# A change to a kernel

A Trainium2 kernel in raw Bass. Each change is traced through the code before it is run; then its result is given, and at the end why.

## The inputs

From the reference program:

~~~python
D_MODEL = 1024
BATCH = 1
SEQ = 512
DEPTH = 2
MEM_LEN = 256
D_FF = 2816
CONV_CH = 256
CONV_W = 31
SC_CH = 256
SC_W = 3
N_HEADS = 8
HEAD_DIM = 64
ATT_W = N_HEADS * HEAD_DIM
IDX_HEADS = 4
IDX_DIM = 64
TOPK_MAX = 256
Q_BLOCK = 128
ROPE_THETA = 10000.0
XA_HEADS = 4
XA_DIM = D_MODEL // XA_HEADS
MIX_W = CONV_CH + SC_CH + ATT_W
SPLIT_SIZES = (CONV_CH, CONV_CH,
               SC_CH, SC_CH, SC_CH,
               ATT_W, ATT_W, ATT_W,
               IDX_HEADS * IDX_DIM, IDX_DIM, IDX_HEADS)
N_IN = sum(SPLIT_SIZES)
SPLIT_POINTS = tuple(int(v) for v in np.cumsum(SPLIT_SIZES)[:-1])
IDX_SCALE = (IDX_HEADS ** -0.5) * (IDX_DIM ** -0.5)
RET_HEADS = 4
RET_QK_DIM = 64
RET_V_DIM = 128
RET_CHUNK = 128
DIFF_HEADS = 4
DIFF_HEAD_DIM = 64
DIFF_V_DIM = 2 * DIFF_HEAD_DIM
FFN_HIDDEN = ((int(math.ceil(8 * D_MODEL / 3)) + 255) // 256) * 256
NORM_EPS = 1e-6
RET_Q_W = RET_HEADS * RET_QK_DIM
RET_V_W = RET_HEADS * RET_V_DIM
DIFF_V_W = DIFF_HEADS * DIFF_V_DIM
def setup_inputs(seed=0):
    out = dict(first_inputs(seed))
    for name, value in second_inputs(seed + 1).items():
        if name != "x":
            out[name + "_2"] = value
    return out
def setup_inputs(seed=0):
    import zlib
    import numpy as np
    out = dict(_drawn_inputs(seed))
    spreads = {}
    factors = {'ffn1_norm': 3.291,
     'conf_ln_g': 4.903,
     'conf_ln_b': 4.841,
     'xa_norm': 8.0,
     'mem_norm': 8.0,
     'ffn2_norm': 5.337,
     'final_norm': 3.314,
     'ret_norm_2': 17.005,
     'diff_norm_2': 12.894,
     'ffn_norm_2': 2.979,
     'final_norm_2': 8.119}
    for name, (base, spread) in spreads.items():
        noise = np.random.default_rng([zlib.crc32(name.encode()), seed]).standard_normal(out[name].shape)
        drawn = base * np.exp(spread * noise) if base else spread * noise
        out[name] = __import__('jax').numpy.asarray(drawn.astype(out[name].dtype))
    for name, factor in factors.items():
        out[name] = (out[name] * factor).astype(out[name].dtype)
    return out
~~~

## The kernel

This version passes the check below. Parts that the changes do not touch are left out, as marked.

~~~python
import math
from contextlib import ExitStack, contextmanager
import numpy as np
import concourse.bass as bass
from concourse import mybir
F32 = mybir.dt.float32
F32R = mybir.dt.float32r
I32 = mybir.dt.int32
ACT = mybir.ActivationFunctionType
ALU = mybir.AluOpType
AX_X = mybir.AxisListType.X
P = 128
S = 512
D = 1024
F = 2816
KT = D // P
NQ = S // P
MEM = 256
RING = 4
CH = KT * P
BIG = 1e30
TAKEN = -3e38
EPS = 1e-6
LN_EPS = 1e-5
TAPS, SC_TAPS = 31, 3
TOPK = 128
ROUNDS = TOPK // 8
PAD, SC_PAD = TAPS - 1, SC_TAPS - 1
MADE, ADDED = 2 * TAPS, 2 * TAPS - 2
LOG_GAMMA = [math.log(1.0 - 2.0 ** (-5 - h)) for h in range(4)]
SLOPE = [2.0 ** (-8.0 * (h + 1) / 4) for h in range(4)]
LAM_INIT = [0.8 - 0.6 * math.exp(-0.3 * m) for m in range(2)]
TWO_PI = (6.28125, 0.0019350051879882812, 2 * math.pi - 6.28125 - 0.0019350051879882812)
ROUND = 1.5 * 2 ** 23
C_ID, C_ONE, C_ROT, C_DIST, C_NEG, C_DEC, C_BIG, C_INV = 0, 128, 256, 384, 896, 1408, 1920, 2048
C_N = C_INV + 1
G_FFN1, G_FINAL, G_MIX, G_XA, G_MEM, G_FFN2, G_ATTN2, G_FINAL2, G_FFNN2 = 0, 16, 24, 40, 56, 72, 88, 104, 112
G_DW, G_DWB = 128, 252
G_JOINT = 280
G_LNG, G_LNB, G_SC, G_RET, G_DIF = 256, 260, 264, 276, 278
G_N = 3 * P
# ... lines 42 to 45 left out
C_AV, C_AG, C_BG, C_CG, C_BH, C_Q, C_K, C_V = 3, 5, 7, 9, 11, 13, 17, 21
IN2 = [12, 16, 20, 21, 13, 17, 22, 23, 14, 18, 0, 2, 15, 19, 4, 5, 1, 3, 6, 7, 8, 9, 10, 11]
D_Q, D_K, D_V = [0, 4, 8, 12], [1, 5, 9, 13], [2, 6]
R_Q, R_K, R_V, R_G = [10, 16], [11, 17], [14, 18], 20
VALUES2 = [c + e for c in D_V + R_V for e in range(2)]
ITEM0 = 4
R_SLOTS = [12, 13, 14, 15, 18, 19, 20, 21]
R_HEADS = {16: (0, 1), 22: (2, 3)}
R_BACK = {20: (0, 1)}
F_GROUPS = [(0, 8), (8, 8), (16, 6)]
F_TILES = F // P
N_FFN = 2 * F_TILES + KT * len(F_GROUPS)
O_MIX = N_FFN
O_OUT = O_MIX + len(IN1)
O_WQ = O_OUT + 8
O_KV = O_WQ + 8
O_WO = O_KV + 16
# ... lines 63 to 68 left out
FREE = -1
L2_AT = [2 * N_L1, 2 * N_L1 + N_L2]
assert all((n + c) % RING < 3 for n in L2_AT for c in D_V + R_V)
LAG = 3
ROPES, SCORES1, TRANS1, PV1, PVMM1 = 11, 32, 48, 12, 8
TAP_STEPS = range(7, 24)
def taps_at(c):
    n = len(TAP_STEPS)
    return range((c - TAP_STEPS[0]) * MADE // n, (c - TAP_STEPS[0] + 1) * MADE // n) if c in TAP_STEPS else range(0)
ROUNDS_AT = [0] * 3 + [2, 2, 1, 3, 3, 4, 3, 3, 3] + [2] * 9 + [2, 1, 1]
LATE_ROUNDS = [0, 1, 1]
assert sum(ROUNDS_AT) + sum(LATE_ROUNDS) == 3 * ROUNDS
def rounds_before(p):
    return sum(ROUNDS_AT[:p])
WTILES = [0, 128, 384, 768]
def constants():
    c = np.zeros((P, C_N), np.float32)
    p = np.arange(P)[:, None]
    m = np.arange(S)[None, :]
    c[:, C_ID:C_ID + P] = np.eye(P)
    for j in range(P):
        c[j + 32 if j % 64 < 32 else j - 32, C_ROT + j] = -1.0 if j % 64 < 32 else 1.0
    dist = 384 + p - m
    c[:, C_DIST:C_DIST + S] = dist
    c[:, C_NEG:C_NEG + S] = np.where(dist >= 0, 0.0, -BIG)
    c[:, C_DEC:C_DEC + S] = np.where(m - p >= 0, m - p, 1e9)
    c[:, C_BIG:C_BIG + P] = np.where(np.arange(P)[None, :] <= p, 0.0, BIG)
    inv = (10000.0 ** (-np.arange(0, 64, 2) / 64)).astype(np.float32)
    c[:, C_INV] = inv[np.arange(P) % 32]
    c[:, C_ONE:C_ONE + P] = 1.0
    return c
class At:
    def __init__(self, base, i=0):
        self.base, self.i = base, i
        self.slot, self.no, self.turn = base % RING, base + 4 * i, base // RING + i
    def plus(self, c):
        return At(self.base + c, self.i)
def swapped(n, c):
    return c if (n - c % 2) % RING < 3 else c ^ 1
class Chain:
    def __init__(self, sem):
        self.sem, self.base, self.k = sem, 0, 0
    def done(self, eng, ins):
        ins.then_inc(self.sem, 1)
        self.k += 1
        eng.wait_ge(self.sem, self.base + self.k)
    @contextmanager
    def loop(self, eng, start, end, per):
        base, k = self.base, self.k
        with eng.Fori(start, end) as i:
            self.base = base + (i - start) * per
            yield i
            assert self.k == k + per, f"per should be {self.k - k}"
        self.base, self.k = base, k + per * (end - start)
def two_blocks(nc, A, out):
    ctx = ExitStack()
    with ctx:
        def sb(name, shape, dt=F32):
            return ctx.enter_context(nc.sbuf_tensor(name, shape, dt))
        def sem(name):
            return ctx.enter_context(nc.semaphore(name))
# ... lines 130 to 138 left out
        with ExitStack() as operands:
            u_hi, u_lo, h_hi, h_lo = (
                operands.enter_context(nc.sbuf_tensor(n, [P, KT * S], F32R)) for n in ("u_hi", "u_lo", "h_hi", "h_lo"))
        spare = sb("spare", [P, 4 * KT * S])
        U_HI, U_LO, H_HI = 0, KT, 2 * KT
        bank = [ctx.enter_context(nc.psum_tensor(f"bank{i}", [P, S], F32)) for i in range(8)]
        def from_slot(n):
            return [bank[(n + i) % RING] for i in range(RING)] + bank[RING:]
        def two_slots(w, p, k):
            slots = slice(p.slot, p.slot + 2) if p.slot < 3 else slice(0, RING, 3)
            return w[:, slots, k * P:(k + 1) * P]
        def block_at(p, t, banks=None):
            o = banks[t // 2] if banks else bank[(p.slot + t // 2) % RING]
            return o[:, t % 2 * 2 * P:t % 2 * 2 * P + 2 * P]
        def view(at, n):
            return mem[:, at:at + n]
        def tile(t, k, n=1):
            if isinstance(k, int):
                return t[:, k * S:(k + n) * S]
            return t[:, bass.ds(k * S, n * S)]
        def col(k):
            return par[:, k:k + 1] if isinstance(k, int) else par[:, bass.ds(k, 1)]
        def f32(ap):
            return ap.bitcast(F32)
# ... lines 163 to 165 left out
        y_buf = [view(13572, S), view(14084, S)]
        square, diag = y_buf
        rope_t = view(14596, S)
        sumsq = rope_t
        conv = [view(15108, S), view(15620, S)]
        gate_t, tanh_t, up_t = view(0, S), view(S, S), view(2 * S, S)
        pair_s = [[tile(spare, U_HI + 2 * b + i) for i in range(2)] for b in range(4)]
        px = [tile(spare, U_HI + 4 + i)[:, 0:MEM] for i in range(4)]
        q_t, k_t, v_t = view(0, 2048), view(2048, 2048), view(4096, 2048)
        work = [view(6144 + WTILES[t], P * (t + 1)) for t in range(NQ)]
        pt = [[view(7424 + 1664 * i, 2048) for i in range(2)],
              [spare[:, U_LO * S + 1664 * i:U_LO * S + 1664 * i + 2048] for i in range(2)]]
        q_idx = [view(7424 + S * h, S) for h in range(2)]
        a_pad = [view(9472 + (PAD + S) * i, PAD + S) for i in range(2)]
        k_idx = view(10556, S)
        tap_t = [tile(spare, H_HI + 6 + i) for i in (0, 1, KT, KT + 1)]
        rot_c, rot_s, rstd_2 = (tile(spare, H_HI + i) for i in (4, 5, KT + 4))
        relu_t = [view(8448 + S * i, S) for i in range(2)]
        c_pad = [view(11520 + (SC_PAD + S) * i, SC_PAD + S) for i in range(2)]
        b_gate = [view(12548 + S * i, S) for i in range(2)]
        yb_t = [view(10752, S), b_gate[0]]
        qx = view(0, 4096)
        km, vm = view(4096, 2048), view(6144, 2048)
        mem_in = view(8192, 2048)
        ptx = [view(10240 + 1024 * i, 1024) for i in range(2)]
        dq_t, dk_t, dv_t = view(0, 1024), view(1024, 1024), view(2048, 2048)
# ... lines 192 to 213 left out
        var, inv = small[:, 24:28], small[:, 28:32]
# ... lines 215 to 224 left out
        D_BANK = ((4, 5), (0, 1))
        V_BANK = (7, 4)
        R_BANK = (6, 5)
        I_BANK = (4, 5, 6, 7)
        S_BANK, T_BANK = (4, 5, 3), (6, 7)
# ... lines 230 to 234 left out
        rounded = sem("rounded")
        split = sem("split")
        tiles = sem("tiles")
        taken = sem("taken")
        u_rounded, u_ready = sem("u_rounded"), sem("u_ready")
        sq_sum = sem("sq_sum")
        stat_mm, stat_var, stat_inv, stat_diag, stat_bc, rstd_set = (
            sem(n) for n in ("stat_mm", "stat_var", "stat_inv", "stat_diag", "stat_bc", "rstd_set"))
        x_set, x_tr = sem("x_set"), sem("x_tr")
        par_tr, par_set, tab_set, pool_set = sem("par_tr"), sem("par_set"), sem("tab_set"), sem("pool_set")
        tab_sin = sem("tab_sin")
        f_tanh, f_prod, f_rounded, f_ready = sem("f_tanh"), sem("f_prod"), sem("f_rounded"), sem("f_ready")
        rot_mm, roped = sem("rot_mm"), sem("roped")
        k_low = sem("k_low")
        wi_tr, wi_set = sem("wi_tr"), sem("wi_set")
        idx_mm, idx_relu, idx_add = sem("idx_mm"), sem("idx_relu"), sem("idx_add")
        pads, a_tanh, a_glu = sem("pads"), sem("a_tanh"), sem("a_glu")
        tap_made, tap_added = sem("tap_made"), sem("tap_added")
        y_made, y_rounded, y_ready = sem("y_made"), sem("y_rounded"), sem("y_ready")
        v_mm, v_set = sem("v_mm"), sem("v_set")
        ln_mean, ln_cent, ln_sq, ln_mm, ln_v, ln_i, ln_d, ln_bc, ln_y, ln_z, ln_t = (
            sem(n) for n in ("ln_mean", "ln_cent", "ln_sq", "ln_mm", "ln_v", "ln_i", "ln_d", "ln_bc", "ln_y", "ln_z", "ln_t"))
        masked = sem("masked")
        s_mm, s_min, p_exp, p_norm, t_mm, t_set, pv_mm = (
            sem(n) for n in ("s_mm", "s_min", "p_exp", "p_norm", "t_mm", "t_set", "pv_mm"))
# ... lines 260 to 269 left out
        W = {n: A[n].rearrange("l (k p) n -> l p k n", p=P) for n in (
# ... lines 271 to 274 left out
        def _(sp_e):
            def load(p, w, l, k0, kn, c, width=P):
                sp_e.wait_ge(split, p.no + 1)
                dst = raw[:, p.slot, 0:kn * P].rearrange("p (k n) -> p k n", n=P)[:, :, 0:width]
                cols = slice(c, c + width) if isinstance(c, int) else bass.ds(c, width)
                sp_e.dma_start(dst, w[l, :, k0:k0 + kn, cols]).then_inc(raw_in[p.slot], 16)
            def load_ffn(n, l, gate, up, down, ahead=0):
                for f0, fn in F_GROUPS:
                    with sp_e.Fori(0 if f0 else ahead, fn // 2) as i:
                        for j in range(4):
                            load(At(n + j, i), W[up if j % 2 else gate], l, 0, KT, (i * 2 + (f0 + j // 2)) * P)
                    n = n + 2 * fn
                    with sp_e.Fori(0, 2) as i:
                        for j in range(4):
                            load(At(n + j, i), W[down], l, f0, fn, (i * 4 + j) * P)
                    n = n + 8
            def load_plain(n, l, name, chunks, first=0, values=False):
                with sp_e.Fori(0, chunks // 4) as i:
                    for j in range(4):
                        load(At(n + j, i), W[name], l, 0, KT, (i * 4 + (first + (swapped(n + j, j) if values else j))) * P)
# ... lines 295 to 319 left out
            for l in range(2):
                n = L1_AT[l]
                load_ffn(n, l, "ffn1_w_gate", "ffn1_w_up", "ffn1_w_down", ahead=1 - l)
                for c in range(N_IN1):
                    first, width = IN1[c if c < C_V else C_V + swapped(n + O_MIX + c, c - C_V)]
                    load(At(n + O_MIX + c), W["w_in"], l, 0, KT, first, width)
                    if c == 9:
                        sp_e.wait_ge(roped, ROPES * l + 1)
                        sp_e.dma_start(k_idx[64:P, :], k_idx[0:64, :]).then_inc(k_low, 16)
                load_plain(n + O_OUT, l, "w_out", 8)
# ... lines 330 to 348 left out
        def _(pe):
            mm = nc.tensor.matmul
            def chunk(p, rhs_hi, rhs_lo, kn=KT, last=None, n=S, ks=None, order=None, to=None, after=None):
                order = order or range(kn)
                ks = ks or order
# ... lines 354 to 371 left out
            def stat(q):
                pe.wait_ge(sq_sum, 8 * q)
                for t in range(NQ):
                    ins = mm(bank[7][:, t:t + 1], sumsq[:, t * P:(t + 1) * P], one, start=True, stop=True)
                if q == 8:
                    for t in range(NQ):
                        ins = mm(bank[7][:, NQ + t:NQ + t + 1], j_sum[:, t * P:(t + 1) * P], one, start=True, stop=True)
                ins.then_inc(stat_mm, 1)
            def spread(q):
                pe.wait_ge(stat_diag, q + 1)
                mm(bank[7][:, :], ones, diag, start=True, stop=True).then_inc(stat_bc, 1)
            def first_two(p, q, j, **kw):
                last = (u_ready, 8 * q + 8)
                if j == 0:
                    pe.wait_ge(u_ready, 8 * q + 6)
                chunk(p, u_hi, u_lo, last=last if j == 0 else None)
                if j == 0 and q and q != 8:
                    stat(q)
                if j == 1 and q and q != 8:
                    spread(q)
            def result_transpose(k):
                pe.wait_ge(z_rounded, k + 1)
                if k >= 2:
                    pe.wait_ge(x_set, 16 + k - 1)
                for t in range(NQ):
                    ins = nc.tensor.transpose(bank[4 + k % 2][:, t * P:(t + 1) * P], z_in[:, k * S + t * P:k * S + (t + 1) * P], ident)
                ins.then_inc(x_tr, 1)
# ... lines 399 to 432 left out
            def plain(at, chunks, hi, lo, n=S, last=None):
                if last is not None:
                    pe.wait_ge(last[0], last[1] - 2)
                    for j in range(4):
                        chunk(At(at + j), hi, lo, n=n, last=last if j == 0 else None)
                with pe.Fori(0 if last is None else 1, chunks // 4) as i:
                    for j in range(4):
                        chunk(At(at + j, i), hi, lo, n=n)
            def rotate(r0, r, n, src, rows=P):
                pe.wait_ge(taken, n + RING + 1)
                if r >= 2:
                    pe.wait_ge(roped, r0 + r - 1)
                mm(bank[R_BANK[r % 2]][0:rows, :], rot[0:rows, 0:rows], src[0:rows, :], start=True, stop=True).then_inc(rot_mm, 1)
            def transposes(e, src, blocks, to, width=P):
                for j in range(blocks):
                    ins = nc.tensor.transpose(bank[to][:, j * P:(j + 1) * P], src[:, j * P:(j + 1) * P], ident)
                ins.then_inc(e, 1)
            def values(p, hi, lo, blocks, outs, last, n=S, after=None):
# ... lines 451 to 456 left out
                for t, o in zip(blocks, outs):
# ... lines 458 to 464 left out
                    elif t == 1:
                        ins.then_inc(v_mm, 1)
            def values_half(n, c, hi, lo, to=None, after=None):
                p, blocks = At(n - c % 2), (2, 3) if c % 2 else (0, 1)
                values(p, hi, lo, blocks, [block_at(p, t, to) for t in blocks], NQ - 1, after=after)
# ... lines 470 to 480 left out
            for l in range(2):
                L = L1_AT[l]
# ... lines 483 to 485 left out
                for c in range(N_IN1):
# ... lines 487 to 489 left out
                        chunk(At(n0 + c), u_hi, u_lo)
                    else:
                        values_half(n0 + c, c - C_V, u_hi, u_lo)
                    p = c - 1
                    if p == 1:
                        rotate(r0, 0, n0, y_buf[0], 64)
                        for t in range(NQ):
                            ins = nc.tensor.transpose(bank[7][:, 4 * t:4 * t + 4], y_buf[0][64:68, t * P:(t + 1) * P],
                                                      const[64:68, C_ID + 64:C_ID + 68])
                        ins.then_inc(wi_tr, 1)
                    if 1 <= p < 3:
                        rotate(r0, p, n0 + p, y_buf[p % 2])
                    if C_Q <= p < C_V:
                        rotate(r0, 3 + p - C_Q, n0 + p, y_buf[p % 2])
                    if p == 3:
                        pe.wait_ge(roped, r0 + 3)
                        pe.wait_ge(k_low, 16 * (l + 1))
                    if 3 <= p < 6:
                        for i in range(4 * p - 12, 4 * p - 8):
                            t, h = 1 + i // 4, i % 4
                            rows = slice(64 * (h % 2), 64 * (h % 2) + 64)
                            if i >= 4:
                                pe.wait_ge(idx_relu, 12 * l + i - 3)
                            mm(bank[I_BANK[i % 4]][:, 0:P * (t + 1)], q_idx[h // 2][rows, t * P:(t + 1) * P],
                               k_idx[rows, 0:P * (t + 1)], start=True, stop=True).then_inc(idx_mm, 1)
                s0, t0 = SCORES1 * l, TRANS1 * l
                pe.wait_ge(roped, r0 + ROPES)
                pe.wait_ge(taken, n0 + N_IN1 + RING)
                pe.wait_ge(v_set, 10 * l + 6)
                def pv_pair(c):
                    pe.wait_ge(t_set, t0 + 8 * c + 8)
                    if c:
                        pe.wait_ge(o_ready, PV1 * l + c)
                    for j in range(NQ):
                        for e in range(2):
                            at = j * S + 64 * (2 * c + e)
                            ins = mm(turned[2][64 * e:64 * e + 64, j * P:S], v_t[:, at:at + 64],
                                     pt[c % 2][e][:, j * S:j * 3 * P + S], start=j == 0, stop=j == NQ - 1)
                    ins.then_inc(pv_mm, 1)
# ... lines 529 to 584 left out
                s0, t0 = SCORES1 * l + 16, TRANS1 * l + 32
                pe.wait_ge(taken, n0 + 8 + RING)
                pe.wait_ge(v_set, 10 * l + 10)
                for i in range(16 + LAG + 2):
# ... lines 589 to 614 left out
            for l in range(2):
                L = L2_AT[l]
# ... lines 617 to 620 left out
                def free_bank(c):
                    if c < 12:
                        return None
                    if c in (R_V[0] + 2, R_V[1] + 2):
                        pe.wait_ge(v_set, v0 + 8 + 3 * R_V.index(c - 2))
                        return FREE
                    return L + (c - 4 if c < 14 else c - 2)
                def blocks_of(c):
                    pe.wait_ge(taken, L + c + RING + 1)
                def d_scores(i):
                    h, t = divmod(i, NQ)
                    if t == 0:
                        blocks_of(D_K[h])
                    if i:
                        pe.wait_ge(s_min, s0 + i)
                    at = h % 2 * S
                    for j in range(2):
                        rows = slice(64 * j, 64 * j + 64)
                        ins = mm(bank[4 + j][:, 0:P * (t + 1)], dq_t[rows, at + t * P:at + (t + 1) * P],
                                 dk_t[rows, at:at + P * (t + 1)], start=True, stop=True)
                    ins.then_inc(s_mm, 1)
                def d_transposes(i):
                    pe.wait_ge(p_norm, s0 + i + 1)
                    if i:
                        pe.wait_ge(t_set, t0 + i)
                    if i == 0:
                        blocks_of(4)
                    if i >= 6 and i % 4 == 2:
                        pe.wait_ge(o_ready, o0 + (i - 6) // 4 + 1)
                    transposes(t_mm, d_s[i % 4][0], i % 4 + 1, 6)
# ... lines 651 to 664 left out
                def d_back(h):
                    pe.wait_ge(d_scaled, 4 * l + h + 1)
                    pe.wait_ge(t_set, t0 + min(4 * h + 6, 16))
                    transposes(d_tr, d_z, NQ, 6)
# ... lines 669 to 681 left out
                def r_values(h):
                    e, x_ = divmod(h, 2)
                    pe.wait_ge(r_dec, 8 * l + 4 * e + 4)
                    blocks_of(R_V[e] + 1)
                    pe.wait_ge(v_set, v0 + 6 + 3 * (e + 1))
                    for t in range(NQ):
                        for j in range(t + 1):
                            ins = mm(r_bank[x_][:, t * P:(t + 1) * P], sd[x_][j][:, (t - j) * P:(t - j + 1) * P],
                                     rv_t[:, j * S + h * P:j * S + (h + 1) * P], start=j == 0, stop=j == t)
                    ins.then_inc(rpv_mm, 1)
                def r_back(h):
                    pe.wait_ge(r_scaled, 4 * l + h + 1)
                    pe.wait_ge(s_min, s0 + 16)
                    if h >= 2:
                        pe.wait_ge(r_out, 4 * l + h - 1)
                    transposes(r_tr, r_z[h % 2], NQ, 4 + h % 2)
# ... lines 698 to 733 left out
                def some(c, ks):
                    chunk(At(n0 + c), h_hi, h_lo, ks=ks, order=order)
# ... lines 736 to 759 left out
        def _(act):
            a = nc.scalar.activation
            chain = Chain(chain_a)
            def round_weights(p, ahead=RING):
                act.wait_ge(raw_in[p.slot], (p.turn + (1 + ahead // 4)) * 16)
                if ahead:
                    act.wait_ge(tiles, p.no + 1)
                a(w_hi[:, p.slot, :], raw[:, p.slot, :], ACT.Copy).then_inc(rounded, 1)
            def finish(q, k, gain):
                a(tile(u_hi, k), tile(x, k), ACT.Copy, scale=col(gain)).then_inc(u_rounded, 1)
            def keep_rstd(q):
                act.wait_ge(stat_bc, q + 1)
                a(rstd[:, :], bank[7][:, :], ACT.Copy).then_inc(rstd_set, 1)
            def step(p, more=True):
                if more:
                    round_weights(p)
            def ffn(n, q, f, gain, more=True, joint=False):
                for g, (f0, fn) in enumerate(F_GROUPS):
                    def pair(p, f_at, h_at):
                        step(p)
                        act.wait_ge(taken, p.no + RING + 1)
                        a(tanh_t, gate_t, ACT.Tanh, scale=0.5).then_inc(f_tanh, 1)
                        step(p.plus(1))
                        act.wait_ge(f_prod, F_TILES * f + f_at + 1)
                        a(tile(h_hi, h_at), gate_t, ACT.Copy).then_inc(f_rounded, 1)
# ... lines 785 to 799 left out
                    def down(p, k, more):
                        step(p, more)
                        if end:
                            act.wait_ge(taken, p.no + RING + 1)
                            finish(q + 1, k, gain + k)
                        if end and joint:
                            a(tile(j_sq, k), tile(x, k), ACT.Square, scale=col(G_FINAL + k)).then_inc(j_squared, 1)
# ... lines 807 to 816 left out
            def plain_finish(n, q, gain):
                with act.Fori(0, 2) as i:
                    for j in range(4):
                        step(At(n + j, i))
                        act.wait_ge(taken, At(n + j, i).no + RING + 1)
                        finish(q, i * 4 + j, i * 4 + (gain + j))
            def values_stored(v0, n, c, dst, scales, to=None, more=True):
                p = At(n - c % 2)
                if c % 2:
                    act.wait_ge(tiles, p.no + 2)
                else:
                    act.wait_ge(v_mm, v0 + c // 2 + 1)
                for t in (2,) if c % 2 else (0, 1):
                    at = t * S + c // 2 * 2 * P
                    a(dst[:, at:at + 2 * P], block_at(p, t, to), ACT.Copy, scale=scales[:, t:t + 1]).then_inc(v_set, 1)
                if c % 2 and more:
                    step(p)
                    step(p.plus(1))
# ... lines 835 to 854 left out
            for l in range(2):
                L = L1_AT[l]
# ... lines 857 to 859 left out
                for c in range(N_IN1):
                    if c < C_V:
                        step(At(n0 + c))
                    if c == 1:
                        keep_rstd(q)
                    p = c - 1
                    if 3 <= p < 6:
                        for i in range(4 * p - 12, 4 * p - 8):
                            act.wait_ge(idx_mm, 12 * l + i + 1)
                            if i >= 2:
                                act.wait_ge(idx_add, 12 * l + i - 1)
                            n = P * (i // 4 + 2)
                            a(relu_t[i % 2][:, 0:n], bank[I_BANK[i % 4]][:, 0:n], ACT.Relu).then_inc(idx_relu, 1)
                    if c in (C_AG, C_AG + 1):
                        act.wait_ge(taken, n0 + c + RING + 1)
                        a(y_buf[c % 2], y_buf[c % 2], ACT.Tanh, scale=0.5).then_inc(a_tanh, 1)
                    for n in taps_at(c):
                        i, j = n % 2, n // 2
                        if n < 2:
                            act.wait_ge(a_glu, 4 * l + i + 1)
                        if n >= 6:
                            act.wait_ge(tap_added, ADDED * l + n - 5)
                        w, src = col(G_DW + 2 * (TAPS * l + j) + i), a_pad[i][:, j:j + S]
                        if j == 0:
                            ins = a(conv[i], src, ACT.Identity, scale=w, bias=col(G_DWB + 2 * l + i))
                        else:
# ... lines 886 to 890 left out
                for i in range(16 + LAG + 3):
# ... lines 892 to 915 left out
                    if i in (10, 11):
# ... lines 917 to 920 left out
                        act.wait_ge(ln_z, 2 * l + c + 1)
                        a(y_buf[c], conv[c], ACT.Tanh, scale=0.5).then_inc(ln_t, 1)
                    if i in (12, 13):
                        c = i - 12
# ... lines 925 to 975 left out
            for l in range(2):
                L = L2_AT[l]
# ... lines 978 to 981 left out
                def decays(e):
                    if e:
                        act.wait_ge(r_dec, 8 * l + 4)
                    for x_ in range(2):
                        a(decay_t[x_], const[:, C_DEC:C_DEC + S], ACT.Exp, scale=LOG_GAMMA[2 * e + x_]).then_inc(dec_set, 1)
                def squares(src, junk, sums, e):
                    for t in range(NQ):
                        ins = a(junk[:, t * P:(t + 1) * P], src[:, t * P:(t + 1) * P], ACT.Square, accum_out=sums[:, t:t + 1])
                    ins.then_inc(e, 1)
                def scale_tokens(dst, src, by, e):
                    for t in range(NQ):
                        ins = a(dst[:, t * P:(t + 1) * P], src[:, t * P:(t + 1) * P], ACT.Copy, scale=by[:, t:t + 1])
                    ins.then_inc(e, 1)
                def d_copy(i):
                    act.wait_ge(t_mm, t0 + i + 1)
                    if i >= 4:
                        act.wait_ge(pv_mm, pv0 + i - 3)
                    a(d_pt[i % 4], bank[6][:, 0:P * (i % 4 + 1)], ACT.Copy).then_inc(t_set, 1)
                def d_exp(i):
                    act.wait_ge(s_min, s0 + i + 1)
                    for j in range(2):
                        p_ = d_s[i % 4][j]
                        ins = a(p_, p_, ACT.Exp, bias=neg_max[2 * (i % 4) + j], scale=-1.0, accum_out=row_sum[2 * (i % 4) + j])
                    ins.then_inc(p_exp, 1)
                def r_scale(h):
                    act.wait_ge(r_inv_set, 2 * l + h // 2 + 1)
                    scale_tokens(r_z[h % 2], turned[2 + h % 2], r_var[:, 4 * h:4 * h + 4], r_scaled)
                def r_copy(h):
                    act.wait_ge(r_tr, 4 * l + h + 1)
                    a(z_t[h], bank[4 + h % 2][:, :], ACT.Copy, scale=col(G_RET + l)).then_inc(r_out, 1)
                def r_round(h):
                    act.wait_ge(r_gated, 4 * l + h + 1)
                    a(tile(h_hi, h), z_t[h], ACT.Copy).then_inc(r_rounded, 1)
# ... lines 1015 to 1073 left out
            for t in range(2):
                yt = y_out[:, t * D:(t + 1) * D]
                a(yt, yt, ACT.Copy, scale=inv[:, t:t + 1]).then_inc(y_scaled[t], 1)
        @block.vector
        def _(v):
            tt, ts, stt = nc.vector.tensor_tensor, nc.vector.tensor_scalar, nc.vector.scalar_tensor_tensor
            chain = Chain(chain_v)
            def rest_of_weights(p, ahead=RING):
                v.wait_ge(rounded, p.no + ahead + 1)
                tt(w_lo[:, p.slot, :], raw[:, p.slot, :], f32(w_hi[:, p.slot, :]), ALU.subtract).then_inc(split, 1)
            def rest(dst_hi, dst_lo, src, scale, e):
                stt(dst_lo, src, scale, f32(dst_hi), ALU.mult, ALU.subtract).then_inc(e, 1)
            def scaled(dst, p, factor=1.0, src=None):
                v.wait_ge(tiles, p.no + 1)
                stt(dst, (src or bank[p.slot])[:, :], factor, rstd[:, :], ALU.mult, ALU.mult).then_inc(taken, 1)
            def values_taken(v0, n, c, dst, scales, to=None, more=True):
                p, at = At(n - 1), 3 * S + c // 2 * 2 * P
                v.wait_ge(tiles, p.no + 2)
                v.wait_ge(v_set, v0 + c // 2 * 3 + 3)
                ts(dst[:, at:at + 2 * P], block_at(p, 3, to), scales[:, 3:4], None, ALU.mult).then_inc(taken, 2)
                if more:
                    rest_of_weights(p)
                    rest_of_weights(p.plus(1))
            def make_diag(values, to, e):
                for t in range(NQ):
                    ins = ts(to[:, t * P:(t + 1) * P], ident, values[:, t:t + 1], None, ALU.mult)
                ins.then_inc(e, 1)
# ... lines 1101 to 1115 left out
            def finish(q, k, gain):
                v.wait_ge(u_rounded, k + 8 * q + 1)
                rest(tile(u_hi, k), tile(u_lo, k), tile(x, k), col(gain), u_ready)
            def residual(p, k, factor):
                v.wait_ge(tiles, p.no + 1)
                stt(tile(x, k), bank[p.slot][:, :], factor, tile(x, k), ALU.mult, ALU.add).then_inc(taken, 1)
            def result(k):
                v.wait_ge(x_tr, 8 + k + 1)
                nc.vector.tensor_copy(y_out.rearrange("p (t d) -> p t d", t=NQ)[:, :, k * P:(k + 1) * P],
                                      bank[4 + k % 2][:, :].rearrange("p (t n) -> p t n", n=P)).then_inc(x_set, 1)
            def ffn(n, q, f, gain, factor, more=True):
                for g, (f0, fn) in enumerate(F_GROUPS):
                    def gate(p, f_at):
                        if f_at is not None:
                            v.wait_ge(f_ready, F_TILES * f + (f_at - 1) + 1)
                        v.wait_ge(tiles, p.no + 1)
                        tt(gate_t, bank[p.slot][:, :], rstd[:, :], ALU.mult).then_inc(taken, 1)
                    def up(p, f_at, h_at):
                        v.wait_ge(tiles, p.no + 1)
                        tt(up_t, bank[p.slot][:, :], rstd[:, :], ALU.mult).then_inc(taken, 1)
                        v.wait_ge(f_tanh, F_TILES * f + f_at + 1)
                        chain.done(v, stt(gate_t, tanh_t, 1.0, gate_t, ALU.add, ALU.mult))
                        tt(gate_t, gate_t, up_t, ALU.mult).then_inc(f_prod, 1)
                        rest_of_weights(p)
                        v.wait_ge(f_rounded, F_TILES * f + f_at + 1)
                        rest(tile(h_hi, h_at), tile(h_lo, h_at), gate_t, 1.0, f_ready)
# ... lines 1142 to 1175 left out
            def plain_finish(n, q, gain):
                with v.Fori(0, 2) as i:
                    for j in range(4):
                        residual(At(n + j, i), i * 4 + j, 1.0)
                        rest_of_weights(At(n + j, i))
                        finish(q, i * 4 + j, i * 4 + (gain + j))
            def normalise(i, p, s_at):
                v.wait_ge(p_exp, s_at + 1)
                chain.done(v, nc.vector.reciprocal(row_inv[i % 4], row_sum[i % 4]))
                ts(p, p, row_inv[i % 4], None, ALU.mult).then_inc(p_norm, 1)
# ... lines 1186 to 1194 left out
            v.wait_ge(x_squared, NQ)
            ts(var, var, 1.0 / D, EPS, ALU.mult, ALU.add).then_inc(stat_var, 1)
            v.wait_ge(stat_inv, 1)
            make_diag(inv, diag, stat_diag)
# ... lines 1199 to 1204 left out
            chain.done(v, stt(ang, turns, -TWO_PI[1], ang, ALU.mult, ALU.add))
            stt(cos_t[:, :], turns, -TWO_PI[2], ang, ALU.mult, ALU.add).then_inc(tab_set, 1)
            v.wait_ge(tab_sin, 1)
            chain.done(v, stt(cos_t[:, :], sin_t[:, :], -2.0, sin_t[:, :], ALU.mult, ALU.mult))
            chain.done(v, ts(cos_t[:, :], cos_t[:, :], 1.0, None, ALU.add))
            stt(sin_t[:, :], sin_t[:, :], 2.0, cos_half, ALU.mult, ALU.mult).then_inc(tab_set, 1)
            for i in range(2):
                pr = lam_in[:, 2 * i * P:(2 * i + 1) * P]
# ... lines 1213 to 1229 left out
            for l in range(2):
                L = L1_AT[l]
                turned = from_slot(L + O_OUT)
                ffn(L, 4 * l, 2 * l, G_MIX + 8 * l, 0.25)
                n0, q, r0 = L + O_MIX, 4 * l + 1, ROPES * l
                def rotary(p, dst, factor=1.0, rows=P):
                    at = At(n0 + p)
                    v.wait_ge(tiles, at.no + 1)
                    tt(y_buf[p % 2][0:rows, :], bank[at.slot][0:rows, :], rot_s[0:rows, :], ALU.mult)
                    if rows < P:
                        tt(y_buf[0][64:68, :], bank[at.slot][64:68, :], rstd[64:68, :], ALU.mult)
                    stt(dst[0:rows, :], bank[at.slot][0:rows, :], factor, rot_c[0:rows, :], ALU.mult, ALU.mult).then_inc(taken, 1)
                def combine(r, p, dst, factor=1.0, rows=P):
                    v.wait_ge(rot_mm, r0 + r + 1)
                    v.wait_ge(taken, n0 + p + RING + 1)
                    stt(dst[0:rows, :], bank[R_BANK[r % 2]][0:rows, :], factor, dst[0:rows, :], ALU.mult, ALU.add).then_inc(roped, 1)
                def top_rounds(first, last):
                    for n in range(first, min(last, 3 * ROUNDS)):
                        w = work[1 + n // ROUNDS]
                        chain.done(v, nc.vector.max(max8, w))
                        chain.done(v, nc.vector.match_replace(w, max8, w, TAKEN))
                def take(c):
                    at = At(n0 + c)
                    if c == 0:
                        rotary(0, k_idx, rows=64)
                    elif c < C_AV:
                        rotary(c, q_idx[c - 1])
                    elif c < C_AG:
                        if c == C_AV:
                            v.wait_ge(pads, l + 1)
                        scaled(a_pad[c - C_AV][:, PAD:], at)
                    elif c < C_BG:
                        scaled(y_buf[c % 2], at)
                    elif c < C_CG:
                        scaled(b_gate[c - C_BG], at)
                    elif c < C_BH:
                        if c == C_CG:
                            for i in range(2):
                                chain.done(v, nc.vector.memset(c_pad[i][:, 0:SC_PAD], 0.0))
                        v.wait_ge(tiles, at.no + 1)
                        tt(c_pad[c - C_CG][:, SC_PAD:], bank[at.slot][:, :], rstd_2, ALU.mult).then_inc(taken, 1)
                    elif c < C_Q:
                        v.wait_ge(tiles, at.no + 1)
                        v.wait_ge(taken, n0 + C_CG + c - C_BH + RING + 1)
                        cp = c_pad[c - C_BH][:, SC_PAD:]
                        tt(cp, bank[at.slot][:, :], cp, ALU.mult).then_inc(taken, 1)
                    elif c < C_K:
                        rotary(c, tile(q_t, c - C_Q), -0.125)
                    elif c < C_V:
                        rotary(c, tile(k_t, c - C_K))
                def rounds():
                    top_rounds(rounds_before(p), rounds_before(p + 1))
                for c in range(N_IN1):
                    if c == 0:
                        rest_of_weights(At(n0))
                        norm_scale(q)
                        continue
                    if c == 1:
                        v.wait_ge(rstd_set, q + 1)
                        tt(rot_s, rstd[:, :], sin_t[:, :], ALU.mult)
                        tt(rstd_2, rstd[:, :], rstd[:, :], ALU.mult)
                        chain.done(v, tt(rot_c, rstd[:, :], cos_t[:, :], ALU.mult))
                        take(0)
                    if c == 2:
                        combine(0, 0, k_idx, rows=64)
                        v.wait_ge(wi_tr, l + 1)
                        ts(w_idx, bank[7][:, 0:16], 1.0 / 16, None, ALU.mult).then_inc(wi_set, 1)
                    if c < C_V:
                        take(c)
                        rest_of_weights(At(n0 + c))
                    elif (c - C_V) % 2:
                        values_taken(10 * l, n0 + c, c - C_V, v_t, inv)
                    p = c - 1
                    if 1 <= p < 3:
                        combine(p, p, q_idx[p - 1])
                    if p == 3:
                        v.wait_ge(wi_set, l + 1)
                    if 3 <= p < 6:
                        for i in range(4 * p - 12, 4 * p - 8):
                            t, h = 1 + i // 4, i % 4
                            v.wait_ge(idx_relu, 12 * l + i + 1)
                            if h:
                                v.wait_ge(idx_add, 12 * l + i)
                            n = P * (t + 1)
                            base = work[t] if h else const[:, C_NEG + S - n:C_NEG + S]
                            stt(work[t], relu_t[i % 2][:, 0:n], w_idx[:, 4 * t + h:4 * t + h + 1], base, ALU.mult, ALU.add)\
                                .then_inc(idx_add, 1)
                        v.wait_ge(idx_add, 12 * l + 4 * p - 8)
                    if p in (C_AG, C_AG + 1):
                        i = p - C_AG
                        v.wait_ge(a_tanh, 2 * l + i + 1)
                        ap = a_pad[i][:, PAD:]
                        stt(ap, y_buf[p % 2], 1.0, ap, ALU.add, ALU.mult).then_inc(a_glu, 1)
                        v.wait_ge(a_glu, 4 * l + i + 1)
                    if C_Q <= p < C_K:
                        combine(3 + p - C_Q, p, tile(q_t, p - C_Q), -0.125)
                    if C_K <= p < C_V:
                        combine(3 + p - C_Q, p, tile(k_t, p - C_K))
                    if p >= 3:
                        rounds()
                def mask_of(t):
                    ts(work[t], work[t], TAKEN / 2, BIG, ALU.is_gt, ALU.mult).then_inc(masked, 1)
                mask_of(1)
                mask_of(2)
                s0, t0 = SCORES1 * l, TRANS1 * l
                for i in range(16 + LAG + 4):
                    if i < 16:
                        t, b = i % 4, i % 4
                        n = P * (t + 1)
                        v.wait_ge(s_mm, s0 + i + 1)
# ... lines 1340 to 1366 left out
                    if i in (1, 2):
                        c = i - 1
                        if c == 0:
                            v.wait_ge(taken, n0 + C_Q + RING)
                        g = G_SC + 2 * SC_TAPS * l + c
                        chain.done(v, ts(yb_t[c], c_pad[c][:, 0:S], col(g), None, ALU.mult))
# ... lines 1373 to 1381 left out
                    if i == 5:
                        v.wait_ge(ln_mean, l + 1)
                        for c in range(2):
                            stt(conv[c], turned[3][:, :], -1.0 / 256, conv[c], ALU.mult, ALU.add).then_inc(ln_cent, 1)
                    if i == 7:
                        v.wait_ge(ln_mm, l + 1)
                        ts(ln_var, turned[3][:, 0:NQ], 1.0 / 256, LN_EPS, ALU.mult, ALU.add).then_inc(ln_v, 1)
                    if i == 8:
                        v.wait_ge(ln_i, l + 1)
# ... lines 1391 to 1395 left out
                    if i in (12, 13):
                        c = i - 12
                        v.wait_ge(ln_t, 2 * l + c + 1)
                        stt(conv[c], y_buf[c], 1.0, conv[c], ALU.add, ALU.mult).then_inc(a_glu, 1)
                    if i in (14, 15):
                        c = i - 14
# ... lines 1402 to 1456 left out
            for l in range(2):
                L = L2_AT[l]
# ... lines 1459 to 1463 left out
                def take2(c):
                    at, src = At(L + c), bank[6] if c == 4 else turned[c % 4] if c < 12 else x_bank[c % 2]
                    if c in D_Q:
                        scaled(tile(dq_t, D_Q.index(c) % 2), at, -0.125, src)
                    elif c in D_K:
                        scaled(tile(dk_t, D_K.index(c) % 2), at, 1.0, src)
                    elif c in R_Q:
                        scaled(tile(rq_t, R_Q.index(c)), at, 1.0, src)
                    elif c in R_K:
                        scaled(tile(rk_t, R_K.index(c)), at, 0.125, src)
                    else:
                        scaled(gate_s[c - R_G], at, 1.0, src)
# ... lines 1476 to 1488 left out
                def d_normalise(i):
                    b = i % 4
                    p0, p1 = d_s[b]
                    r0_, r1_ = row_inv[2 * b], row_inv[2 * b + 1]
                    v.wait_ge(p_exp, s0 + i + 1)
                    chain.done(v, nc.vector.reciprocal(small[:, 16 + 2 * b:18 + 2 * b], small[:, 8 + 2 * b:10 + 2 * b]))
                    chain.done(v, ts(r1_, r1_, neg_lam[:, l:l + 1], None, ALU.mult))
                    chain.done(v, ts(p1, p1, r1_, None, ALU.mult))
                    stt(p0, p0, r0_, p1, ALU.mult, ALU.add).then_inc(p_norm, 1)
                def r_decay(r):
                    e, j = divmod(r, NQ)
                    if j == 0:
                        v.wait_ge(dec_set, 4 * l + 2 * e + 2)
                        if e:
                            v.wait_ge(rpv_mm, 4 * l + 2)
                    v.wait_ge(r_mm, 8 * l + r + 1)
                    for x_ in range(2):
                        ins = tt(sd[x_][j], r_bank[x_][:, 0:S - j * P], decay_t[x_][:, 0:S - j * P], ALU.mult)
                    ins.then_inc(r_dec, 1)
                def variance(sums, e):
                    ts(sums, sums, 1.0 / P, EPS, ALU.mult, ALU.add).then_inc(e, 1)
                def gate(h):
                    v.wait_ge(g_tanh, 4 * l + h + 1)
                    chain.done(v, stt(gate_s[h], tanh_g[h % 2], 1.0, gate_s[h], ALU.add, ALU.mult))
                def gated(h):
                    v.wait_ge(r_out, 4 * l + h + 1)
                    stt(z_t[h], z_t[h], 0.5, gate_s[h], ALU.mult, ALU.mult).then_inc(r_gated, 1)
                def r_rest(h):
                    v.wait_ge(r_rounded, 4 * l + h + 1)
                    rest(tile(h_hi, h), tile(h_lo, h), z_t[h], 1.0, r_ready)
                for c in range(24):
# ... lines 1520 to 1543 left out
                    if l == 0 and 4 <= c < 12:
                        k = c - 4
                        if k == 0:
                            v.wait_ge(j_set, 1)
                        stt(tile(x, k), tile(x, k), col(G_FINAL + k), j_scale, ALU.mult, ALU.mult).then_inc(x_set, 1)
                    if c - 1 >= R_G:
                        gate(c - 1 - R_G)
# ... lines 1551 to 1576 left out
            v.wait_ge(stat_mm, 12)
            ts(var, bank[7][:, 0:NQ], 1.0 / D, EPS, ALU.mult, ALU.add).then_inc(stat_var, 1)
            v.wait_ge(stat_inv, 13)
            v.wait_ge(x_set, 24)
            for t in range(2, NQ):
                yt = y_out[:, t * D:(t + 1) * D]
                ts(yt, yt, inv[:, t:t + 1], None, ALU.mult).then_inc(y_scaled[t], 1)
        @block.gpsimd
        def _(pool):
            tt, ts = nc.gpsimd.tensor_tensor, nc.gpsimd.tensor_scalar
            chain = Chain(chain_p)
            def add_square(k):
                chain.done(pool, tt(square, tile(x, k), tile(x, k), ALU.mult))
                tt(sumsq, sumsq, square, ALU.add).then_inc(sq_sum, 1)
            def clear_sum():
                chain.done(pool, nc.gpsimd.memset(sumsq, 0.0))
# ... lines 1593 to 1607 left out
            def norm_inv(q):
                pool.wait_ge(stat_var, q + 1)
                if q == 8:
                    chain.done(pool, tt(j_inv, j_var, minus_half[:, 0:NQ], ALU.pow))
                tt(inv, var, minus_half[:, 0:NQ], ALU.pow).then_inc(stat_inv, 1)
            nc.gpsimd.memset(par_in[:, 2 * P:3 * P], 0.0).then_inc(pool_set, 1)
            nc.gpsimd.memset(minus_half, -0.5).then_inc(pool_set, 1)
# ... lines 1615 to 1617 left out
            for l in range(2):
                L = L1_AT[l]
# ... lines 1620 to 1648 left out
            for l in range(2):
                L = L2_AT[l]
# ... lines 1651 to 1653 left out
                def power(var_, c, ready, count, e):
                    pool.wait_ge(ready, count)
                    tt(var_[:, c], var_[:, c], minus_half[:, c], ALU.pow).then_inc(e, 1)
# ... lines 1657 to 1666 left out
INPUTS = [
# ... lines 1668 to 1673 left out
def kernel(**inputs):
    import concourse.bacc as bacc
    from concourse.bass_utils import run_bass_kernel_spmd as run
    nc = bacc.Bacc("TRN2", target_bir_lowering=False, num_devices=1)
    arrays = {f"in_{name}": np.ascontiguousarray(inputs[name]) for name in INPUTS}
    arrays["in_consts"] = constants()
    aps = {name[3:]: nc.dram_tensor(name, a.shape, mybir.dt.from_np(a.dtype), kind="ExternalInput").ap()
           for name, a in arrays.items()}
    out = nc.dram_tensor("out", (1, S, D), F32, kind="ExternalOutput").ap()
    two_blocks(nc, aps, out)
    r = run(nc, [arrays], core_ids=[0])
    return r.results[0]["out"]
~~~

## The check

Each version is built for the chip and then run in the instruction-level simulator with its race detector on. The run must end, and the outputs must be finite and agree with the reference within bounds. A version can fail by a data race, a semaphore race, a deadlock, NaN or inf, wrong values, a read of memory that it has not written, or a refusal by the build. The simulator fills memory that was never written with NaN and refuses most reads of bytes that still belong to an earlier tile. The race detector takes semaphore waits and drains, with what follows from them, as order. Queue order serves between TensorE's matmuls and transposes, except in the row-tile case below; on another engine it does not order a compute instruction's write after an earlier compute instruction's read, whatever the distance. It also counts as data races, when nothing orders them, two engines on one PSUM bank and 32-partition quadrant, reads included; two matmuls from different row tiles of one tiling mode into one bank and quadrant; and two Pool instructions in which different Q7 cores both read or both write the same 16 partitions, the cores being counted from each operand's start partition. A wait on an engine's compute instruction covers its earlier compute instructions. Most reads of SBUF or PSUM bytes last written under another tensor's name are refused, padding included.

## Change 1, to the kernel above

~~~diff
--- before.py
+++ after.py
@@ -87,14 +87,14 @@
     m = np.arange(S)[None, :]
     c[:, C_ID:C_ID + P] = np.eye(P)
     for j in range(P):
-        c[j + 32 if j % 64 < 32 else j - 32, C_ROT + j] = -1.0 if j % 64 < 32 else 1.0
+        c[j + 32 if j % 64 < 32 else j - 32, C_ROT + j] = 1.0
     dist = 384 + p - m
     c[:, C_DIST:C_DIST + S] = dist
     c[:, C_NEG:C_NEG + S] = np.where(dist >= 0, 0.0, -BIG)
     c[:, C_DEC:C_DEC + S] = np.where(m - p >= 0, m - p, 1e9)
     c[:, C_BIG:C_BIG + P] = np.where(np.arange(P)[None, :] <= p, 0.0, BIG)
     inv = (10000.0 ** (-np.arange(0, 64, 2) / 64)).astype(np.float32)
-    c[:, C_INV] = inv[np.arange(P) % 32]
+    c[:, C_INV] = inv[np.arange(P) % 32] * np.where(np.arange(P) % 64 < 32, 1.0, -1.0)
     c[:, C_ONE:C_ONE + P] = 1.0
     return c
 class At:
@@ -176,6 +176,7 @@
         pt = [[view(7424 + 1664 * i, 2048) for i in range(2)],
               [spare[:, U_LO * S + 1664 * i:U_LO * S + 1664 * i + 2048] for i in range(2)]]
         q_idx = [view(7424 + S * h, S) for h in range(2)]
+        halves = q_idx
         a_pad = [view(9472 + (PAD + S) * i, PAD + S) for i in range(2)]
         k_idx = view(10556, S)
         tap_t = [tile(spare, H_HI + 6 + i) for i in (0, 1, KT, KT + 1)]
@@ -244,7 +245,7 @@
         par_tr, par_set, tab_set, pool_set = sem("par_tr"), sem("par_set"), sem("tab_set"), sem("pool_set")
         tab_sin = sem("tab_sin")
         f_tanh, f_prod, f_rounded, f_ready = sem("f_tanh"), sem("f_prod"), sem("f_rounded"), sem("f_ready")
-        rot_mm, roped = sem("rot_mm"), sem("roped")
+        rot_mm, roped, changed = sem("rot_mm"), sem("roped"), [sem(f"changed{i}") for i in range(2)]
         k_low = sem("k_low")
         wi_tr, wi_set = sem("wi_tr"), sem("wi_set")
         idx_mm, idx_relu, idx_add = sem("idx_mm"), sem("idx_relu"), sem("idx_add")
@@ -499,8 +500,6 @@
                         ins.then_inc(wi_tr, 1)
                     if 1 <= p < 3:
                         rotate(r0, p, n0 + p, y_buf[p % 2])
-                    if C_Q <= p < C_V:
-                        rotate(r0, 3 + p - C_Q, n0 + p, y_buf[p % 2])
                     if p == 3:
                         pe.wait_ge(roped, r0 + 3)
                         pe.wait_ge(k_low, 16 * (l + 1))
@@ -870,6 +869,15 @@
                                 act.wait_ge(idx_add, 12 * l + i - 1)
                             n = P * (i // 4 + 2)
                             a(relu_t[i % 2][:, 0:n], bank[I_BANK[i % 4]][:, 0:n], ACT.Relu).then_inc(idx_relu, 1)
+                    if C_Q <= p < C_V:
+                        act.wait_ge(taken, n0 + p + RING + 1)
+                        if p == C_Q:
+                            act.wait_ge(idx_relu, 12 * (l + 1))
+                        if p >= C_Q + 2:
+                            act.wait_ge(roped, r0 + 3 + p - C_Q - 1)
+                        for h in range(4):
+                            at, to = 32 * h, 32 * (h ^ 1)
+                            act.dma_start(halves[p % 2][to:to + 32, :], y_buf[p % 2][at:at + 32, :]).then_inc(changed[p % 2], 16)
                     if c in (C_AG, C_AG + 1):
                         act.wait_ge(taken, n0 + c + RING + 1)
                         a(y_buf[c % 2], y_buf[c % 2], ACT.Tanh, scale=0.5).then_inc(a_tanh, 1)
@@ -1243,6 +1251,9 @@
                     v.wait_ge(rot_mm, r0 + r + 1)
                     v.wait_ge(taken, n0 + p + RING + 1)
                     stt(dst[0:rows, :], bank[R_BANK[r % 2]][0:rows, :], factor, dst[0:rows, :], ALU.mult, ALU.add).then_inc(roped, 1)
+                def combine_halves(p, dst, factor):
+                    v.wait_ge(changed[p % 2], 64 * (4 * l + (p - C_Q) // 2 + 1))
+                    stt(dst, halves[p % 2], factor, dst, ALU.mult, ALU.add).then_inc(roped, 1)
                 def top_rounds(first, last):
                     for n in range(first, min(last, 3 * ROUNDS)):
                         w = work[1 + n // ROUNDS]
@@ -1294,6 +1305,10 @@
                         combine(0, 0, k_idx, rows=64)
                         v.wait_ge(wi_tr, l + 1)
                         ts(w_idx, bank[7][:, 0:16], 1.0 / 16, None, ALU.mult).then_inc(wi_set, 1)
+                    if C_Q <= c - 2 < C_K:
+                        combine_halves(c - 2, tile(q_t, c - 2 - C_Q), -0.125)
+                    if C_K <= c - 2 < C_V:
+                        combine_halves(c - 2, tile(k_t, c - 2 - C_K), 1.0)
                     if c < C_V:
                         take(c)
                         rest_of_weights(At(n0 + c))
@@ -1321,10 +1336,6 @@
                         ap = a_pad[i][:, PAD:]
                         stt(ap, y_buf[p % 2], 1.0, ap, ALU.add, ALU.mult).then_inc(a_glu, 1)
                         v.wait_ge(a_glu, 4 * l + i + 1)
-                    if C_Q <= p < C_K:
-                        combine(3 + p - C_Q, p, tile(q_t, p - C_Q), -0.125)
-                    if C_K <= p < C_V:
-                        combine(3 + p - C_Q, p, tile(k_t, p - C_K))
                     if p >= 3:
                         rounds()
                 def mask_of(t):
~~~

### Trace

1. The hunks in order.
   - `constants()`: the `C_ROT` entries become +1, and `C_INV` gets a minus sign on rows with p % 64 >= 32.
   - `halves = q_idx`: columns 7424..8448 of `mem` get a second use.
   - Two semaphores `changed0` and `changed1`.
   - PE: the rotations of p = 13..20 on banks 6 and 5 are removed, with their waits.
   - ACT: four DMAs per p, from `y_buf[p % 2]` to `halves[p % 2]`.
   - Vector: `combine_halves` is defined and called at c = p + 2 ahead of `take(c)`; the old `combine` at c = p + 1 is removed.

2. Signs. Before, out[j] = -y[j+32]·sin for low j and +y[j-32]·sin for high j. The angle is now negative on high rows, so `rot_s` there is -rstd·sin. For the three index rotations, `rot` of ones gives low j: src[j+32] = -y·sin, and high j: src[j-32] = +y·sin. These are the same values. For `rows=64` both partners lie inside 0..63. The weight rows 64:68 use `rstd`, not the table.

3. Does the table survive a negative angle? `cos_t` becomes `1 - 2 sin²`, which is even. `sin_t` becomes `2·sin·cos_half`, which is odd as long as `cos_half` is even. The line that makes `cos_half` is left out. The reduced angle after subtracting `turns` already took both signs, and `ROUND = 1.5 * 2 ** 23` rounds negatives as well. The printed lines give no error.

4. DMA mapping. h = 0: rows 0..31 go to 32..63; h = 1: 32..63 to 0..31; h = 2: 64..95 to 96..127; h = 3: 96..127 to 64..95. So `halves[j]` holds the partner of j, sign included. `stt(dst, halves, factor, dst)` keeps -0.125 for q and 1.0 for k. Each side is a 32-row by 512-column fp32 piece of SBUF, issued from ACT, with a legal increment of 16.

5. Counts on `changed`. p = 13: sem 1, wait 64·(0+1) = 64. p = 14: sem 0, 64. p = 15: sem 1, 128. p = 20: sem 0, 64·(7//2+1) = 256. In layer 1, p = 13 waits 64·5 = 320 after 256 from layer 0. Four DMAs share a semaphore, and the Trainium skill's DMA page warns that a partial count across DMAs proves nothing. Could group p+2 fill the count of group p? ACT waits `roped >= r0 + 3 + p - C_Q - 1`: for p = 15 that is r0+4, reached only by `combine_halves(13)`, which had waited for 64. Groups of one parity never overlap, so each wait needs every increment issued so far.

6. `roped` totals: 3 from `combine`, 8 from `combine_halves` (c = 15..22). C_V = 21 plus four value chunks gives N_IN1 = 25, so all eight occur. The sum is 11 = ROPES, and PE's `pe.wait_ge(roped, r0 + ROPES)` still holds.

7. Source buffer. `rotary(p)` writes `y_buf[p % 2]`, then its `stt` increments `taken`. ACT waits `taken, n0 + p + RING + 1`, which covers the earlier `tt`. Overwrite: `take(15)` writes `y_buf[1]`; just before it `combine_halves(13)` waits until the DMAs of p = 13 have landed. For c = 13 and 14 the earlier readers are the `a_glu` instructions, with waits on them at p = 5 and 6.

8. Read-after-write on Vector. The old `combine` waited on `taken` before reading `dst`; the new one does not. Is `tile(q_t, 0)` ordered? The rotary `stt` increments `taken`, ACT waits for it, issues the DMAs, and their `changed` is awaited by Vector. The chain orders it.

9. Destination. Could PE still read `q_idx` when p = 13 writes `halves[1]`? ACT waits `idx_relu >= 12 * (l + 1)`; relu 11 waited for `idx_mm` 12l+12, the last index matmul. p = 14 follows on the same queue behind that wait. At p = 15 the overwrite of `halves[1]` waits for the combine of 13.

10. Neighbours in `mem`: `work[3]` ends at 6912+512 = 7424, `relu_t` begins at 8448, `a_pad` at 9472, `k_idx` at 10556. Only `pt[0][0]` (7424..9472) overlaps. Its data comes from transposes that PE issues after the `roped` 11 wait, hence after the last read of `halves`. `mem_in` (8192..10240) overlaps too, but also overlaps `pt[0]`; its load is left out and was already bound to follow the attention.

11. Deadlock. Vector at c = 15 waits for DMAs issued by ACT at c = 14. ACT needs `step(14)` first, with tile 14 computed, and `taken` for 13. Vector's iteration 14 already needed the rounding of that step in `rest_of_weights`, so taps through c = 13 are past. At p = 15 ACT (c = 16) waits for `roped` from Vector c = 15, an earlier trip. Last: p = 20 is issued at ACT c = 21, needs the combine of 18 (Vector c = 20), and feeds Vector c = 22. No cycle appears.

12. Removed PE waits were `taken` for p and `roped` for r-1. Did they guard values banks? The wait inside `values` is left out. Values at c = 21 and 22 reuse the banks of tiles 17 and 18. Their weights come from `rest_of_weights(At(n0+17))` and `(n0+18)`, which Vector issues after `take(17)` and `take(18)`, so a wait on `split` for those weights also covers the bank reads. The scores keep the waits after the loop.

13. Names. `r0` is used in the ACT block; its three setup lines are left out (857 to 859). Vector sets `r0` in the matching place. No missing name can be shown. Two more semaphores stay small against the 256 on the core, of which some are reserved, though the total cannot be formed.

14. After the loop, ACT's tanh into `y_buf` at i = 10 waits for `ln_z`, which ACT raises behind a wait for `ln_y`, from Vector work after all combines, so the DMA reads of p = 19 and 20 are over.

15. No fault is found. The riskiest new access is the DMA overwrite of `halves[p % 2]`, against the index matmuls at first and against Vector's combine two trips back later; `act.wait_ge(idx_relu, 12 * (l + 1))` and the `roped` wait close it. What remains is in the left-out lines: `cos_half`, the `values` wait and ACT's `r0`. The forecast is a pass.

Verdict before the run: it passes the check (chance of passing: 82 in 100).

### Result

The version deadlocked.

~~~text
DeadlockException: Deadlock detected!
simulate(): machine quiescent with 10 timeline(s) still parked — deadlock:
  Core 0: DVE waits for PE, PE waits for DVE.
  The program has branches, so an instruction said to be still to come may never run.
  Core 0: DVE is stuck at I-23021 (EventSemaphore, just before kernel.py:1253): rot_mm (Sem147) is 5 and must be >= 12. PE I-7554 (Matmult, kernel.py:446) would add 1, but comes 1 instruction after I-7553, where PE is stuck.
  Core 0: PE is stuck at I-7553 (EventSemaphore, just before kernel.py:446): taken (Sem126) is 275 and must be >= 276. DVE I-23027 (TensorScalarPtr, kernel.py:1249) would add 1, but comes 4 instructions after I-23021, where DVE is stuck; 180 more instructions would add to it.
  Core 0: SP is stuck at I-1236 (DMACopy, kernel.py:329): roped (Sem148) is 11 and must be >= 12. DVE I-23022 (TensorScalarPtr, kernel.py:1253) would add 1, but comes 1 instruction after I-23021, where DVE is stuck; 10 more instructions would add to it.
  Core 0: ACT is stuck at I-17207 (Activation, kernel.py:766): tiles (Sem125) is 273 and must be >= 274. PE I-7580 (Matmult, kernel.py:370) would add 1, but comes 26 instructions after
~~~

## Trying a fix

DVE is stuck in `combine` (1253): `rot_mm` is 5, 12 needed. That is `v.wait_ge(rot_mm, r0 + r + 1)` at l = 1, r = 0, with `r0 = ROPES * l` = 11. By removing PE's `rotate` for p = 13..20, the change left three increments per layer: three from layer 0, plus r = 0 and 1 of layer 1. PE's third rotation wants `taken` 276, which `take(2)` supplies after this very `combine`. SP's `roped` 12 would come from that combine; the ACT entry, waiting for `tiles`, is cut off. Step 6 recounted `roped` only. `roped` still gains 11 per layer, so `ROPES` and `r0` must stay; only the `rot_mm` wait needs a base of 3 per layer. No other printed wait uses `rot_mm`.

~~~diff
--- before.py
+++ after.py
@@ -1249,5 +1249,5 @@
                     stt(dst[0:rows, :], bank[at.slot][0:rows, :], factor, rot_c[0:rows, :], ALU.mult, ALU.mult).then_inc(taken, 1)
                 def combine(r, p, dst, factor=1.0, rows=P):
-                    v.wait_ge(rot_mm, r0 + r + 1)
+                    v.wait_ge(rot_mm, 3 * l + r + 1)
                     v.wait_ge(taken, n0 + p + RING + 1)
                     stt(dst[0:rows, :], bank[R_BANK[r % 2]][0:rows, :], factor, dst[0:rows, :], ALU.mult, ALU.add).then_inc(roped, 1)
~~~

Layer 0 keeps its waits of 1, 2, 3; layer 1 now waits for 4, 5, 6, exactly what its three rotations supply, so each combine still follows its own matmul. PE's `roped` waits and the `changed` counts, 320 upward in layer 1, agree with the code. What the deadlock hid is the end of the run: values under the sign-carrying table, with `cos_half` left out, and layer 1's DMAs. A pass is likely. Chance of passing: 86 in 100.

The patched version passed the check.

The run confirms the count: layer 1's three rotations now meet their waits, and the check's comparison of values, which the deadlock had kept from being reached, passed too; the patched version was not run on a chip. The patch cures the fault and adds no order beyond each combine after its own matmul. It gives up no part of the change, and no other printed wait needs mending.

## Why change 1 failed

A wait above all the increments that a semaphore ever gets never ends; this follows from the code and the message. Before the change the eight later rotations brought `rot_mm` to `ROPES` per layer, so one base `r0` suited both `rot_mm` and `roped`. A chip would hang too (not run): the Trainium skill's hang page names unsatisfiable semaphore waits as a cause.

The trace in hindsight. Step 1 listed the rotations as removed, but no step then recounted `rot_mm`. Step 6 passed over this second semaphore on the base `r0`, and counted on the three surviving `combine` calls without checking the wait inside them. Step 12 listed the removed waits, `taken` and `roped`, but not the removed increment `.then_inc(rot_mm, 1)`.

Three printed places would have shown the fault: `mm(...).then_inc(rot_mm, 1)` in `rotate`, the surviving calls for r = 0, 1 and 2, and `v.wait_ge(rot_mm, r0 + r + 1)` with `r0 = ROPES * l`, evaluated at l = 1.

Step 11's "No cycle appears" is false as a result: it followed only the new DMA path at p = 13 to 20 and never entered layer 1 at c = 2. Step 15's "No fault is found" and its forecast are wrong with it, and so is its "What remains is in the left-out lines": the fault stood in printed lines. The counts in steps 5 and 6 hold on a recount.

Step 10's "Only `pt[0][0]`" is false: besides `mem_in`, which the step adds itself, `vm` (6144..8192) also overlaps `halves` (7424..8448); the failure did not come from it. Step 10's closing remark about the `mem_in` load rested on unseen lines.

To carry over. When a change removes instructions that increment a semaphore, recount that semaphore against every surviving wait, in the later trips of a loop as well as the first, above all where one base such as `r0` serves two semaphores whose counts per layer no longer agree.
